# Overflow path of the mixture-of-experts layer: the unrolled expert and hidden-block loops become nested runtime loops inside the conditional

A Trainium2 kernel in Tile, reviewed for correctness before it was run.

## The reference

~~~python
import jax, jax.numpy as jnp
from jax import lax
import numpy as np
D_MODEL = 1024
BATCH = 1
SEQ = 256
DEPTH = 2
CHUNK = 64
N_MEM = 256
ROPE_THETA = 10000.0
LN_EPS = 1e-5
POOL_GROUPS = 4
POOL_GROUP_DIM = 128
POOL_WINDOWS = (2, 4, 8, 16)
POOL_WIDTH = POOL_GROUPS * POOL_GROUP_DIM
ATT_HEADS = 8
ATT_HEAD_DIM = 64
ATT_WIDTH = ATT_HEADS * ATT_HEAD_DIM
IDX_HEADS = 8
IDX_HEAD_DIM = 64
TOPK_MAX = 256
Q_BLOCK = 128
MEM_HEADS = 4
MEM_HEAD_DIM = 128
MEM_WIDTH = MEM_HEADS * MEM_HEAD_DIM
N_BRANCH = 3
BRANCH_WIDTH = 512
IN_WIDTHS = (POOL_WIDTH, ATT_WIDTH, ATT_WIDTH, ATT_WIDTH, IDX_HEADS * IDX_HEAD_DIM,
             IDX_HEAD_DIM, IDX_HEADS, MEM_WIDTH, N_BRANCH * D_MODEL)
D_IN = sum(IN_WIDTHS)
N_EXPERTS = 16
N_GROUPS = 4
EXPERTS_PER_GROUP = N_EXPERTS // N_GROUPS
TOP_K_EXPERTS = 2
GROUP_SCORE_TOPK = 2
D_EXPERT = 512
MOE_BLOCK = 128
DN_ALPHA = (2 * DEPTH) ** 0.25
DN_BETA = (8 * DEPTH) ** -0.25
kernel_name = 'hybrid_pool_dsa_mem_moe_deepnorm'
def layer_norm(x, g, b):
    xf = x.astype(jnp.float32)
    mu = jnp.mean(xf, axis=-1, keepdims=True)
    var = jnp.mean(jnp.square(xf - mu), axis=-1, keepdims=True)
    y = (xf - mu) * lax.rsqrt(var + LN_EPS) * g.astype(jnp.float32) + b.astype(jnp.float32)
    return y.astype(x.dtype)
def rotary(x, positions):
    half = x.shape[-1] // 2
    inv_freq = ROPE_THETA ** (-jnp.arange(half, dtype=jnp.float32) / half)
    ang = positions.astype(jnp.float32)[..., None] * inv_freq
    cos = jnp.cos(ang)[:, :, None, :]
    sin = jnp.sin(ang)[:, :, None, :]
    xf = x.astype(jnp.float32)
    x1, x2 = xf[..., :half], xf[..., half:]
    out = jnp.concatenate([x1 * cos - x2 * sin, x2 * cos + x1 * sin], axis=-1)
    return out.astype(x.dtype)
def pool_branch(u, pool_w, pool_scale):
    B, S, _ = u.shape
    u = u.reshape(B, S, POOL_GROUPS, POOL_GROUP_DIM)
    t = jnp.arange(S)
    outs = []
    for g, w in enumerate(POOL_WINDOWS):
        ug = u[:, :, g].astype(jnp.float32)
        cs = jnp.cumsum(ug, axis=1)
        lagged = jnp.pad(cs, ((0, 0), (w, 0), (0, 0)))[:, :S]
        cnt = jnp.minimum(t + 1, w).astype(jnp.float32)[None, :, None]
        outs.append((cs - lagged) / cnt - ug)
    d = jnp.stack(outs, axis=2).astype(u.dtype)
    mixed = jnp.einsum('bsgc,gce->bsge', d, pool_w).reshape(B, S, POOL_WIDTH)
    return mixed * pool_scale
def dsa_branch(q, k, v, iq, ik, iw, positions):
    B, S, _ = q.shape
    q = rotary(q.reshape(B, S, ATT_HEADS, ATT_HEAD_DIM), positions)
    k = rotary(k.reshape(B, S, ATT_HEADS, ATT_HEAD_DIM), positions)
    v = v.reshape(B, S, ATT_HEADS, ATT_HEAD_DIM)
    iq = rotary(iq.reshape(B, S, IDX_HEADS, IDX_HEAD_DIM), positions)
    ik = rotary(ik[:, :, None, :], positions)[:, :, 0]
    iw = iw * (IDX_HEADS ** -0.5)
    n_sel = min(TOPK_MAX, S // 4)
    nb = S // Q_BLOCK
    key_chunk = jnp.arange(S) // CHUNK
    def to_blocks(a):
        return a.reshape(B, nb, Q_BLOCK, *a.shape[2:]).swapaxes(0, 1)
    def attend_block(args):
        blk, qb, iqb, iwb = args
        t = blk * Q_BLOCK + jnp.arange(Q_BLOCK)
        q_chunk = t // CHUNK
        admissible = key_chunk[None, :] <= q_chunk[:, None]
        rel = jax.nn.relu(jnp.einsum('bqhd,bsd->bqhs', iqb, ik) * (IDX_HEAD_DIM ** -0.5))
        score = jnp.einsum('bqhs,bqh->bqs', rel, iwb).astype(jnp.float32)
        score = jnp.where(admissible[None], score, -jnp.inf)
        _, sel = lax.top_k(score, n_sel)
        valid = (sel // CHUNK) <= q_chunk[None, :, None]
        kg = jax.vmap(lambda kk, ii: kk[ii])(k, sel)
        vg = jax.vmap(lambda vv, ii: vv[ii])(v, sel)
        s = jnp.einsum('bqhd,bqkhd->bqhk', qb, kg).astype(jnp.float32) * (ATT_HEAD_DIM ** -0.5)
        s = jnp.where(valid[:, :, None, :], s, -jnp.inf)
        p = jax.nn.softmax(s, axis=-1).astype(vg.dtype)
        return jnp.einsum('bqhk,bqkhd->bqhd', p, vg)
    out = lax.map(attend_block, (jnp.arange(nb), to_blocks(q), to_blocks(iq), to_blocks(iw)))
    return out.swapaxes(0, 1).reshape(B, S, ATT_WIDTH)
def memory_branch(mq, mem, w_mem_kv):
    B, S, _ = mq.shape
    M = mem.shape[1]
    kv = jnp.einsum('bmd,de->bme', mem, w_mem_kv)
    mk, mv = jnp.split(kv, 2, axis=-1)
    mk = mk.reshape(B, M, MEM_HEADS, MEM_HEAD_DIM)
    mv = mv.reshape(B, M, MEM_HEADS, MEM_HEAD_DIM)
    q = mq.reshape(B, S, MEM_HEADS, MEM_HEAD_DIM)
    s = jnp.einsum('bshd,bmhd->bhsm', q, mk).astype(jnp.float32) * (MEM_HEAD_DIM ** -0.5)
    p = jax.nn.softmax(s, axis=-1).astype(mv.dtype)
    return jnp.einsum('bhsm,bmhd->bshd', p, mv).reshape(B, S, MEM_WIDTH)
def token_mixing(x, mem, positions, w_in, b_in, pool_w, pool_scale, w_mem_kv, w_br, w_out):
    B, S, D = x.shape
    proj = jnp.einsum('bsd,de->bse', x, w_in) + b_in
    split_points = np.cumsum(IN_WIDTHS)[:-1].tolist()
    u_pool, q, k, v, iq, ik, iw, mq, gate_logits = jnp.split(proj, split_points, axis=-1)
    gates = jax.nn.sigmoid(gate_logits.astype(jnp.float32)).astype(x.dtype).reshape(B, S, N_BRANCH, D)
    branches = (pool_branch(u_pool, pool_w, pool_scale),
                dsa_branch(q, k, v, iq, ik, iw, positions),
                memory_branch(mq, mem, w_mem_kv))
    merged = jnp.zeros_like(x)
    for n in range(N_BRANCH):
        merged = merged + gates[:, :, n] * jnp.einsum('bsc,cd->bsd', branches[n], w_br[n])
    return jnp.einsum('bsd,de->bse', merged, w_out)
def route(x2, w_router, router_bias):
    scores = jax.nn.sigmoid(jnp.einsum('nd,de->ne', x2, w_router).astype(jnp.float32))
    biased = scores + router_bias.astype(jnp.float32)
    grouped = biased.reshape(-1, N_GROUPS, EXPERTS_PER_GROUP)
    group_score = lax.top_k(grouped, GROUP_SCORE_TOPK)[0].sum(-1)
    best = jnp.argmax(group_score, axis=-1).astype(jnp.int32)
    within = jnp.take_along_axis(grouped, best[:, None, None], axis=1)[:, 0]
    _, local = lax.top_k(within, TOP_K_EXPERTS)
    expert_idx = (best[:, None] * EXPERTS_PER_GROUP + local).astype(jnp.int32)
    w = jnp.take_along_axis(scores, expert_idx, axis=1)
    w = w / jnp.sum(w, axis=-1, keepdims=True)
    return expert_idx, w
def moe(x2, w_router, router_bias, w1, w3, w2):
    N, D = x2.shape
    expert_idx, gate_w = route(x2, w_router, router_bias)
    n_assign = N * TOP_K_EXPERTS
    n_blk = -(-n_assign // MOE_BLOCK) + N_EXPERTS
    flat_e = expert_idx.reshape(-1)
    flat_tok = jnp.repeat(jnp.arange(N, dtype=jnp.int32), TOP_K_EXPERTS)
    flat_g = gate_w.reshape(-1).astype(x2.dtype)
    order = jnp.argsort(flat_e)
    e_sorted = flat_e[order]
    counts = jax.ops.segment_sum(jnp.ones_like(flat_e), flat_e, num_segments=N_EXPERTS)
    padded = ((counts + MOE_BLOCK - 1) // MOE_BLOCK) * MOE_BLOCK
    pad_end = jnp.cumsum(padded)
    pad_start = pad_end - padded
    start = jnp.cumsum(counts) - counts
    rank = jnp.arange(n_assign, dtype=jnp.int32) - start[e_sorted]
    dest = pad_start[e_sorted] + rank
    slot_tok = jnp.full((n_blk * MOE_BLOCK,), N, jnp.int32).at[dest].set(flat_tok[order])
    slot_gate = jnp.zeros((n_blk * MOE_BLOCK,), x2.dtype).at[dest].set(flat_g[order])
    blk_e = jnp.minimum(jnp.searchsorted(pad_end, jnp.arange(n_blk) * MOE_BLOCK, side='right'),
                        N_EXPERTS - 1).astype(jnp.int32)
    x_pad = jnp.concatenate([x2, jnp.zeros((1, D), x2.dtype)], axis=0)
    def run_block(args):
        e, toks = args
        xb = x_pad[toks]
        h = jax.nn.silu(xb @ w1[e]) * (xb @ w3[e])
        return h @ w2[e]
    yb = lax.map(run_block, (blk_e, slot_tok.reshape(n_blk, MOE_BLOCK)))
    y = yb.reshape(-1, D) * slot_gate[:, None]
    return jnp.zeros((N + 1, D), x2.dtype).at[slot_tok].add(y)[:N]
def setup_inputs(seed: int = 0) -> dict:
    key = jax.random.key(seed)
    ks = jax.random.split(key, 20)
    f32 = jnp.float32
    nrm = lambda k, shape, scale: jax.random.normal(k, shape, f32) * scale
    return {
        'x': nrm(ks[0], (BATCH, SEQ, D_MODEL), 1.0),
        'mem': nrm(ks[1], (BATCH, N_MEM, D_MODEL), 1.0),
        'positions': jnp.broadcast_to(jnp.arange(SEQ, dtype=jnp.int32)[None], (BATCH, SEQ)),
        'w_in': nrm(ks[2], (DEPTH, D_MODEL, D_IN), D_MODEL ** -0.5),
        'b_in': nrm(ks[3], (DEPTH, D_IN), 0.02),
        'pool_w': nrm(ks[4], (DEPTH, POOL_GROUPS, POOL_GROUP_DIM, POOL_GROUP_DIM), POOL_GROUP_DIM ** -0.5),
        'pool_scale': 1.0 + nrm(ks[5], (DEPTH, POOL_WIDTH), 0.02),
        'w_mem_kv': nrm(ks[6], (DEPTH, D_MODEL, 2 * MEM_WIDTH), D_MODEL ** -0.5),
        'w_br': nrm(ks[7], (DEPTH, N_BRANCH, BRANCH_WIDTH, D_MODEL), DN_BETA * BRANCH_WIDTH ** -0.5),
        'w_out': nrm(ks[8], (DEPTH, D_MODEL, D_MODEL), DN_BETA * D_MODEL ** -0.5),
        'ln1_g': 1.0 + nrm(ks[9], (DEPTH, D_MODEL), 0.02),
        'ln1_b': nrm(ks[10], (DEPTH, D_MODEL), 0.02),
        'w_router': nrm(ks[11], (D_MODEL, N_EXPERTS), D_MODEL ** -0.5),
        'router_bias': nrm(ks[12], (N_EXPERTS,), 0.01),
        'w1': nrm(ks[13], (DEPTH, N_EXPERTS, D_MODEL, D_EXPERT), D_MODEL ** -0.5),
        'w3': nrm(ks[14], (DEPTH, N_EXPERTS, D_MODEL, D_EXPERT), D_MODEL ** -0.5),
        'w2': nrm(ks[15], (DEPTH, N_EXPERTS, D_EXPERT, D_MODEL), DN_BETA * D_EXPERT ** -0.5),
        'ln2_g': 1.0 + nrm(ks[16], (DEPTH, D_MODEL), 0.02),
        'ln2_b': nrm(ks[17], (DEPTH, D_MODEL), 0.02),
    }
def reference(x, mem, positions, w_in, b_in, pool_w, pool_scale, w_mem_kv, w_br, w_out,
              ln1_g, ln1_b, w_router, router_bias, w1, w3, w2, ln2_g, ln2_b):
    B, S, D = x.shape
    for l in range(DEPTH):
        mix = token_mixing(x, mem, positions, w_in[l], b_in[l], pool_w[l], pool_scale[l],
                           w_mem_kv[l], w_br[l], w_out[l])
        x = layer_norm(DN_ALPHA * x + mix, ln1_g[l], ln1_b[l])
        ffn = moe(x.reshape(B * S, D), w_router, router_bias, w1[l], w3[l], w2[l]).reshape(B, S, D)
        x = layer_norm(DN_ALPHA * x + ffn, ln2_g[l], ln2_b[l])
    return x
_drawn_inputs = setup_inputs
def setup_inputs(seed=0):
    import zlib
    import numpy as np
    out = dict(_drawn_inputs(seed))
    spreads = {}
    factors = {'b_in': 3.962, 'pool_scale': 6.046}
    for name, (base, spread) in spreads.items():
        noise = np.random.default_rng([zlib.crc32(name.encode()), seed]).standard_normal(out[name].shape)
        drawn = base * np.exp(spread * noise) if base else spread * noise
        out[name] = __import__('jax').numpy.asarray(drawn.astype(out[name].dtype))
    for name, factor in factors.items():
        out[name] = (out[name] * factor).astype(out[name].dtype)
    return out
~~~

## The kernel before

This version passed the check below.

Parts that the change does not touch are left out, as marked.

~~~python
import math
from contextlib import ExitStack
import numpy as np
import concourse.bacc as _bacc
import concourse.bass as bass
import concourse.tile as tile
from concourse import mybir
from concourse.bass_utils import run_bass_kernel_spmd
F32 = mybir.dt.float32
F32R = mybir.dt.float32r
BF = mybir.dt.bfloat16
I32 = mybir.dt.int32
U32 = mybir.dt.uint32
AF = mybir.ActivationFunctionType
OP = mybir.AluOpType
AX = mybir.AxisListType
PSUM = bass.MemoryType.PSUM
D = 1024
T = 256
NL = 2
NE = 16
CAP = 64
HALF = CAP // 2
UNITS = ((0, 1), (2, 3), (4, 5, 6, 7), (8, 9), (10, 11), (12, 13), (14, 15))
NU = len(UNITS)
FIXED = 4
ALPHA = float((2 * NL) ** 0.25)
EPS = 1e-5
WINDOWS = (2, 4, 8, 16)
LOOK = 3
NSP = 4
BACK = 3.0
POLL = 3
TOL = 0.25
R9, R3, R10, R13, R14, R18, R20 = 9, 3, 14, 16, 16, 20, 23
BORD = 0, 2, 1
AFF = 0, 2
PRE = 1
ROPE = 2.0
RJ = 14, 8, 8
MKP = 24, 20, 12
MKJ = (5, 'w1'), (5, 'w3'), (6, 'w1')
KEEP = 1
EARLY = 2
POOLC = 352
C_ID, C_RK, C_I4, C_SGN, C_INVF, C_N = 0, 128, 192, 196, 197, 198
P_BC, P_PS, P_LN, P_RB, P_N = 0, 90, 98, 162, 178
L_WR, L_FIX, L_ONE, L_TRI, L_N = 0, 128, 192, 320, 448
B_IQ, B_Q, B_K, B_MQ, B_U, B_G, B_IKW, NB = 0, 4, 8, 12, 16, 20, 44, 45
class Clock:
    WAIT = 0.15
    SAME = {"P": 0.0, "V": 0.12, "A": 0.12, "G": 0.12}
# ... lines 53 to 132 left out
def body(tc, out, xT, xtok, memT, pos, cst, par, lay, pw, vb, lnr, wi, wik, wm, wb, wo, w1, w3, w2):
# ... lines 134 to 136 left out
    V, S, G, PE = (Engine(e, k, clk) for e, k in ((nc.vector, "V"), (nc.scalar, "A"), (nc.gpsimd, "G"), (nc.tensor, "P")))
    ctx.enter_context(tc.manual_schedule())
    cp = ctx.enter_context(tc.tile_pool(name="cp", bufs=1))
    slots = ctx.enter_context(tc.tile_pool(name="slots", bufs=1))
    sm = ctx.enter_context(tc.tile_pool(name="sm", bufs=2))
    ps = ctx.enter_context(tc.tile_pool(name="ps", bufs=2, space=PSUM))
    def pj(name):
        return clk.alloc("pj", 2, ps.tile([128, 512], F32, name=name, tag="pj", bufs=2))
    def at(name):
        return clk.alloc("at", 4, ps.tile([128, 512], F32, name=name, tag="at", bufs=4))
    def tr(name):
        return clk.alloc("tr", 2, ps.tile([128, 512], F32, name=name, tag="tr", bufs=2))
    NH = 27
# ... lines 150 to 164 left out
    def take(name, shape, dt=F32):
# ... lines 166 to 168 left out
        return slots.tile(shape, dt, name=name, tag=h)
    def again(slot, name, shape, dt=F32):
        return slots.tile(shape, dt, name=name, tag=held[slot])
# ... lines 172 to 219 left out
    def plan(l):
        def add(key, src, c):
            stream.append(((l,) + key, [128, src.shape[-1] // c, c], src.rearrange("p (k c) -> p k c", c=c)))
        pos_ = {"iq": 0, "q": 1, "k": 2, "v": 3, "mq": 4, "u": 5}
# ... lines 224 to 257 left out
    C = cp.tile([128, C_N], F32, name="C")
    P = cp.tile([128, P_N], F32, name="P")
    ident = C[:, C_ID:C_ID + 128]
    tri = cp.tile([128, 128], BF, name="tri")
    ones = cp.tile([128, 128], BF, name="ones")
    half = cp.tile([128, 2], F32, name="half")
    gs8 = cp.tile([128, 2, 8], F32, name="gs8")
    Z = {}
# ... lines 266 to 276 left out
    flags = {}
    def run_chains(force=False):
        moved = True
        while moved:
# ... lines 281 to 363 left out
    class Late:
        def __getitem__(self, i):
# ... lines 366 to 370 left out
            return X["x"][i]
    def unit_cm(l, nm, i, c, x, evac, m=128, last=False):
        ck = get(l, nm, i)
        def fn(h, lo):
# ... lines 375 to 420 left out
    def rstd_of(mv, meanwhile=()):
# ... lines 422 to 425 left out
        ve = sm.tile([128, 2], F32, name="ve", tag="ve")
        y = sm.tile([128, 2], F32, name="yn", tag="yn")
        z = sm.tile([128, 2], F32, name="zn", tag="zn")
        V.tensor_scalar(ve, mv[:, :, 1], EPS, None, op0=OP.add)
        G.tensor_tensor(y, ve, half[:, 0:2], op=OP.pow)
        v2 = sm.tile([128, 2], F32, name="v2", tag="ve")
# ... lines 432 to 443 left out
    def row_pairs(nm, lhs, rhs, i):
        K = 128 * (i + 1)
# ... lines 446 to 517 left out
    for hf in range(2):
        ks = slice(4 * hf, 4 * hf + 4)
        nc.sync.dma_start(xraw[:, ks], xv[:, ks])
        nc.sync.dma_start(ck[:, ks], src[:, ks])
    live[key] = ck
    nxt[0] = 1
# ... lines 524 to 532 left out
    rc = cp.tile([128, 2], F32, name="rc")
# ... lines 534 to 542 left out
    x0 = [take("x_" + a, [128, 8, 256], F32R) for a in "hl"]
    w0 = again("sp0", "wsp", [128, 2, 8, 128], F32R)
    nsplit[0] = 1
    for hf in range(2):
        for q in range(2 * hf, 2 * hf + 2):
            qs = slice(2 * q, 2 * q + 2)
            S.copy(x0[0][:, qs], xraw[:, qs])
            V.tensor_tensor(x0[1][:, qs], xraw[:, qs], x0[0][:, qs].bitcast(F32), op=OP.subtract)
        ks = slice(4 * hf, 4 * hf + 4)
        S.copy(w0[:, 0, ks], ck[:, ks, 0:128])
        V.tensor_tensor(w0[:, 1, ks], ck[:, ks, 0:128], w0[:, 0, ks].bitcast(F32), op=OP.subtract)
    X = {"x": x0}
# ... lines 555 to 557 left out
    def load_layer(l, rope):
# ... lines 559 to 564 left out
        nc.sync.dma_start(Z["aux"][:, 1024:1536],
                            bass.AP(tensor=vb.tensor, offset=vb.offset + l * 512, ap=[[0, 128], [1, 512]]))
        nc.sync.dma_start(Z["aux"][:, 1536:2048], pw[l])
        if l == 0:
# ... lines 569 to 573 left out
    for l in range(NL):
# ... lines 575 to 602 left out
        iw = sm.tile([128, 2, 8], F32, name="iw", tag="iw", bufs=1)
        bmask = [aux[:, 512 + 256 * i:768 + 256 * i] for i in range(2)]
        def c_index():
# ... lines 606 to 610 left out
            for a in (0, 64):
                V.tensor_copy(ikt[a:a + 64, 0], ikw[0:64])
                V.tensor_copy(ikt[a:a + 32, 1], ikw[32:64])
                V.tensor_copy(ikt[a + 32:a + 64, 1], ikw[0:32])
            yield rdy(ikw, bank="tr")
            p = tr("iwt")
            for i in range(2):
                PE.transpose(p[:, i * 8:(i + 1) * 8], ikw[64:72, i * 128:(i + 1) * 128], ident[64:72, 64:72])
            V.tensor_scalar(iw, p[:, 0:16].rearrange("p (i h) -> p i h", h=8), 8.0 ** -0.5, 0.125,
                            op0=OP.mult, op1=OP.mult)
# ... lines 621 to 624 left out
            for i in range(2):
                K = 128 * (i + 1)
# ... lines 627 to 646 left out
                for r in range(8):
                    m8 = sm.tile([128, 8], F32, name="m8", tag="m8")
# ... lines 649 to 667 left out
        def c_att():
# ... lines 669 to 671 left out
            for i in range(2):
                K = 128 * (i + 1)
                nk = i + 1
                mx = sm.tile([128, 8], F32, name="mx", tag="mx")
                nm = sm.tile([128, 8], F32, name="nm", tag="nm")
                su = sm.tile([128, 8], F32, name="su", tag="su")
# ... lines 678 to 703 left out
                for h in range(0, 8, nh_):
                    yield rdy(pp[:, h:h + nh_], bank="tr")
                    p = tr("ptr")
                    for a in range(nh_):
                        for b in range(nk):
                            o = (a * nk + b) * 128
                            PE.transpose(p[:, o:o + 128], pp[:, h + a, b * 128:(b + 1) * 128], ident)
                    yield rdy(p, e="A")
                    S.copy(pTv[:, h:h + nh_].rearrange("p h b t -> p (h b t)"), p)
                for hp in range(4):
                    yield rdy(pTv[:, 2 * hp:2 * hp + 2], bank="tr")
                    p = tr("av")
                    for b in range(nk):
                        for a in range(2):
                            h = 2 * hp + a
                            PE.matmul(p[a * 64:a * 64 + 64, 0:128], vv[:, b, h * 64:(h + 1) * 64], pTv[:, h, b],
                                      start=b == 0, stop=b == nk - 1)
                    ts_ = slice(i * 128, (i + 1) * 128)
                    yield rdy(p, e="A")
                    S.copy(dsa[:, 0, hp, ts_], p[:, 0:128])
# ... lines 724 to 727 left out
        def c_mem():
# ... lines 729 to 737 left out
            for i in range(2):
                ts_ = slice(i * 128, (i + 1) * 128)
                mx = sm.tile([128, 4], F32, name="mmx", tag="mmx")
                nm = sm.tile([128, 4], F32, name="mnm", tag="mnm")
                su = sm.tile([128, 4], F32, name="msu", tag="msu")
                for h2 in range(2):
                    yield rdy(mq, mk, bank="at")
                    p = at("ms").rearrange("p (a k) -> p a k", k=256)
                    for a in range(2):
                        h = 2 * h2 + a
                        PE.matmul(p[:, a], mq[:, h, ts_], mk[:, h], start=True, stop=True)
                    hs = slice(2 * h2, 2 * h2 + 2)
                    yield rdy(p, e="V")
                    V.tensor_reduce(mx[:, hs], p, axis=AX.X, op=OP.max)
# ... lines 752 to 761 left out
                for h in range(0, 4, 2):
                    yield rdy(pp[:, h:h + 2], bank="tr")
                    p = tr("mtr")
                    for a in range(2):
                        for b in range(2):
                            o = (2 * a + b) * 128
                            PE.transpose(p[:, o:o + 128], pp[:, h + a, b * 128:(b + 1) * 128], ident)
                    yield rdy(p, e="A")
                    S.copy(pTv[:, h:h + 2].rearrange("p h b t -> p (h b t)"), p)
                for h in range(4):
                    yield rdy(pTv[:, h], bank="tr")
                    p = tr("mav")
                    for b in range(2):
                        PE.matmul(p[:, 0:128], mvv[:, b, h * 128:(h + 1) * 128], pTv[:, h, b], start=b == 0, stop=b == 1)
# ... lines 776 to 781 left out
        def c_pool():
# ... lines 783 to 801 left out
            for g in range(4):
                yield rdy(u[:, g], bank="tr")
                p = tr("pm")[:, 0:256]
                PE.matmul(p, pwt[:, g], u[:, g], start=True, stop=True)
                o = P_PS + l * 4 + g
# ... lines 807 to 813 left out
        wc = sm.tile([128, 32], F32, name="wc", tag="wc", bufs=1)
        def c_router():
# ... lines 816 to 823 left out
            V.tensor_reduce(ws[:, 16:32], t.rearrange("p k e -> p e k"), axis=AX.X, op=OP.add)
            yield rdy(ws, bank="tr")
            p = tr("wc")
            PE.matmul(p[:, 0:32], aux2[:, 1536 + L_ONE:1536 + L_ONE + 128], ws, start=True, stop=True)
            yield rdy(p, e="V")
# ... lines 829 to 877 left out
        names = ("pl", "dsa", "memo")
        for at_, n in enumerate(BORD):
            settle(("pl", "att", "memo")[n])
            if at_ == 2:
                settle()
            for u in range(4):
                ck = get(l, "wb", 2 * at_ + u // 2)
                def fb(h, lo, at_=at_, n=n, u=u):
# ... lines 886 to 888 left out
                    if at_ == 2 and u % 2 == 0:
                        mg.append(take(f"mg_{u // 2}", [128, 2, 4, 256], F32R))
                        ring(R14)
                    p = (pj if u % 2 else tr)("wb").rearrange("p (a t) -> p a t", t=256)
                    for a in range(2):
                        for k in range(4):
                            cs = slice(a * 128, (a + 1) * 128)
                            mm3(p[:, a], h[:, k, cs], lo[:, k, cs], E[names[n]][:, 0, k], E[names[n]][:, 1, k], k == 0, k == 3)
                    cs = slice(2 * u, 2 * u + 2)
                    m, t = gt[BORD[0]][:, cs], gt[n][:, cs]
                    V.scalar_tensor_tensor(t, t, 1.0, p, op0=OP.add, op1=OP.mult)
                    if at_:
                        V.tensor_tensor(m, m, t, op=OP.add)
                    if at_ == 2:
                        def fin():
                            ms = slice(2 * (u % 2), 2 * (u % 2) + 2)
                            h, lo = mg[u // 2][:, 0, ms], mg[u // 2][:, 1, ms]
                            S.activation(h, m, AF.Copy, scale=0.5)
# ... lines 907 to 913 left out
        st = sm.tile([128, 2, 4, 6], F32, name="st", tag="st", bufs=1)
        mv = sm.tile([128, 2, 2], F32, name="mvar", tag="mvar")
# ... lines 916 to 918 left out
        def router_last(i):
            nT = aux2[:, 0:512].rearrange("p (k t) -> p k t", t=256)
            p = tr("xtr")
            for kk in range(2):
                PE.transpose(p[:, kk * 128:kk * 128 + 128], xt[:, i, (6 + kk) * 128:(7 + kk) * 128], ident)
            S.copy(nT[:, :, i * 128:(i + 1) * 128], p[:, 0:256].rearrange("p (k t) -> p k t", t=128))
            def go():
                for k in (6, 7):
                    PE.matmul(lg[i], nT[:, k - 6, i * 128:(i + 1) * 128], wrg[:, k], start=False, stop=k == 7)
            return go
        def router(g):
            def go():
                nT = aux2[:, 512 * (g % 3):512 * (g % 3) + 512].rearrange("p (k t) -> p k t", t=256)
                if g < 3:
                    yield rdy(xt[:, :, g * 256:(g + 1) * 256], bank="tr")
                p = tr("xtr")
                for i in range(2):
                    for kk in range(2):
                        k = 2 * g + kk
                        PE.transpose(p[:, kk * 256 + i * 128:kk * 256 + (i + 1) * 128],
                                     xt[:, i, k * 128:(k + 1) * 128], ident)
                if g < 3:
                    yield rdy(p, e="A")
# ... lines 942 to 950 left out
        for g, kq in ((0, 0), (1, 0), (0, 1), (1, 1), (2, 0), (2, 1), (3, 0), (3, 1)):
            ck = get(l, "wo", g)
            def fo(h, lo, g=g, kq=kq):
# ... lines 954 to 957 left out
                if (g, kq) == (1, 0):
                    S.activation(sm.tile([128, 2], F32, name="sgm", tag="zn"), half, AF.Sigmoid)
                if kq == 0:
                    po[g] = [at("wo") for _ in range(2)]
                for i in range(2):
                    p = po[g][i][:, 0:256]
                    for kk in range(4):
                        k = 4 * kq + kk
                        ts_ = slice(i * 128, (i + 1) * 128)
                        mm3(p, mg[kq][:, 0, kk, ts_], mg[kq][:, 1, kk, ts_], h[:, kk], lo[:, kk], k == 0, k == 7)
                        if (g, kq, i, kk) == (3, 1, 1, EARLY):
# ... lines 969 to 988 left out
        nm = sm.tile([128, 2], F32, name="nmean", tag="mnm")
        nb = sm.tile([128, 2], F32, name="nb", tag="msu")
        lt = sm.tile([128, 2, 16], F32, name="lt", tag="r_a", bufs=1)
        def centred(i):
            return lambda: V.scalar_tensor_tensor(lt[:, i], wc[:, 0:16], nm[:, i:i + 1], lg[i], op0=OP.mult, op1=OP.add)
        y = rstd_of(mv, (lambda: V.tensor_scalar(nm, mv[:, :, 0], -1.0, None, op0=OP.mult), centred(0), centred(1)))
        nh = [take("nh_h", [128, 2, D], F32R), take("nh_l", [128, 2, D], F32R)]
        warm(50)
        def rt(shape, name, dt=F32, tag=None):
            return sm.tile(shape, dt, name=name, tag=tag or "r_" + name, bufs=1)
# ... lines 999 to 1003 left out
        for i, h in ((0, 0), (1, 0), (0, 1), (1, 1)):
            cs = slice(h * 512, (h + 1) * 512)
            for dst in (nh[0], xt) if h == 0 else (nh[0],):
                S.activation(dst[:, i, cs], xt[:, i, cs], AF.Identity, bias=nb[:, i:i + 1], scale=y[:, i:i + 1])
# ... lines 1008 to 1018 left out
        t1 = sm.tile([128, 8], F32, name="t1", tag="m8")
        t2 = sm.tile([128, 8], F32, name="t2", tag="mx")
# ... lines 1021 to 1029 left out
        ne = sm.tile([128, 2, 4], F32, name="ne", tag="su")
        V.tensor_tensor(ne, bc1(C[:, C_I4:C_I4 + 4], 2), ix[:, :, 0:1].broadcast_to([128, 2, 4]), op=OP.not_equal)
        val = rt([128, 2, 16], "val")
        V.scalar_tensor_tensor(val.rearrange("p i (g e) -> p (i g) e", e=4), bcl(ne.rearrange("p i g -> p (i g)"), 4), -1.0e30,
# ... lines 1034 to 1041 left out
        V.tensor_scalar(mb, val, float(np.float32(2.0e38)), None, op0=OP.is_equal)
        rk = tr("rk")
        PE.matmul(rk[:, 0:16], tri, mb[:, 0], start=True, stop=True)
        PE.matmul(rk[:, 16:32], ones, mb[:, 0], start=True, stop=False)
        PE.matmul(rk[:, 16:32], tri, mb[:, 1], start=False, stop=True)
        PE.matmul(rk[:, 32:48], ones, mb[:, 0], start=True, stop=False)
        PE.matmul(rk[:, 32:48], ones, mb[:, 1], start=False, stop=True)
        rkv = rk[:, 0:48].rearrange("p (i e) -> p i e", e=16)
        rkm = rt([128, 2, 16], "rkm", tag="r_a")
        V.scalar_tensor_tensor(rkm, mb, -1024.0, rkv[:, 0:2], op0=OP.mult, op1=OP.add)
        xg = again("xg", "xg", [128, 8, 256])
        gsl = sm.tile([128, 8], F32, name="gsl", tag="nm")
        Gt = rt([128, 2, 16], "Gt", tag="r_val")
        Go = rt([128, 2, 16], "Go")
        Gs = []
        fl = rt([1, 1], "fl", I32)
        PT, PQ = {}, {}
        pq0 = sm.tile([128, 2, 256], F32R, name="Pq", tag="pq", bufs=1)
# ... lines 1060 to 1064 left out
        def onehot(qd):
            Pq = PQ[qd] = slot() if qd else pq0.rearrange("p i (a t) -> p (i a) t", t=128)[:, 0:2]
            for jj, u in enumerate(groups[qd]):
                ne_, e0 = len(UNITS[u]), UNITS[u][0]
                r = 128 // ne_
                src = rkmP if e0 >= FIXED else rkm
                for i in range(2):
                    V.tensor_tensor(Pq[:, i, jj * 128:jj * 128 + 128].rearrange("p (e r) -> p e r", r=r),
                                    bc1(C[:, C_RK:C_RK + r], ne_), bcl(src[:, i, e0:e0 + ne_], r), op=OP.is_equal)
        def gather(qd, banks, c0=0, c1=8):
            Pq = PQ[qd]
# ... lines 1076 to 1086 left out
        def gates_moe():
            tmp = sco
            V.tensor_tensor(tmp, mb, sco, op=OP.mult)
            ws = sm.tile([128, 2], F32, name="ws", tag="zn")
# ... lines 1091 to 1096 left out
            V.tensor_copy(Gs[0][:, :, 0], GtP)
            V.tensor_tensor(Gs[0][:, :, 1], GtP, Gs[0][:, :, 0].bitcast(F32), op=OP.subtract)
            V.memset(isq[:, 0:FIXED], 0.0)
            V.tensor_scalar(isq[:, FIXED:], place, 4.0, float(HALF), op0=OP.is_lt, op1=OP.mult)
            V.tensor_tensor(r2, rkv, bc1(isq, 3), op=OP.add)
            V.scalar_tensor_tensor(Go, r2[:, 0:2], float(CAP), Gt, op0=OP.is_ge, op1=OP.mult)
            cm = sm.tile([128, 1], F32, name="cm", tag="ve")
            V.tensor_reduce(cm, r2[:, 2], axis=AX.X, op=OP.max)
            V.tensor_scalar(fl, cm[0:1], float(CAP), None, op0=OP.is_gt)
        def slot_gates(qd):
            Pq = PQ[qd]
            p = pj("gs")
            us_ = groups[qd]
            for jj in range(len(us_)):
                for i in range(2):
                    PE.matmul(p[:, jj * 32:(jj + 1) * 32], Pq[:, i, jj * 128:(jj + 1) * 128],
                              Gs[0][:, i].rearrange("p h e -> p (h e)"), start=i == 0, stop=i == 1)
            for jj, u in enumerate(us_):
                n = 128 // len(UNITS[u])
                for a, e in enumerate(UNITS[u]):
                    r, o = slice(n * a, n * a + n), jj * 32 + e
                    V.tensor_reduce(gsl[r, u:u + 1], p[r, o:o + 17:16], axis=AX.X, op=OP.add)
        def placement(qd):
            Pq = PQ.pop(qd)
            p = tr("pt")
            nj = len(groups[qd])
            for jj in range(nj):
                for i in range(2):
                    PE.transpose(p[:, jj * 256 + i * 128:jj * 256 + (i + 1) * 128],
                                 Pq[:, i, jj * 128:(jj + 1) * 128].bitcast(F32), ident)
            t = slot() if qd else pq0[:, 1:2]
            V.tensor_copy(t, p[:, 0:256 * nj].rearrange("p (j t) -> p j t", t=256))
            PT[qd] = t
        def overflow(acc):
            v_ = nc.values_load(fl[0:1, 0:1], min_val=0, max_val=1)
            with tc.If(v_ > 0):
                xo = again("nh_h", "xo", [128, 8, 256])
                for k in range(8):
                    p = tr("oxt")
                    for i in range(2):
                        PE.transpose(p[:, i * 128:(i + 1) * 128], xt[:, i, k * 128:(k + 1) * 128], ident)
                    if k < 4:
                        V.tensor_copy(xo[:, k], p[:, 0:256])
                    else:
                        V.tensor_scalar(xo[:, k], p[:, 0:256], ln_col(l, 0, k), ln_col(l, 1, k), op0=OP.mult, op1=OP.add)
                for e in range(NE):
                    for f in range(4):
                        wt = again("nh_l", "wt", [128, 2, 8, 128])
                        fs = slice(f * 128, (f + 1) * 128)
                        for i, w in enumerate((w1, w3)):
                            nc.gpsimd.dma_start(wt[:, i], w[l, e].rearrange("p (k c) -> p k c", c=512)[:, :, fs])
                        ph = [tr("oh1"), tr("oh3")]
                        for w in range(2):
                            for k in range(8):
                                PE.matmul(ph[w][:, 0:256], wt[:, w, k], xo[:, k], start=k == 0, stop=k == 7)
                        w2t = again("nh_l", "w2t", [128, 1280])
                        ht = w2t[:, 1024:1280]
                        S.activation(ht, ph[0][:, 0:256], AF.Silu)
                        V.tensor_tensor(ht, ht, ph[1][:, 0:256], op=OP.mult)
                        for i in range(2):
                            PE.transpose(ph[0][:, 256 + i * 128:384 + i * 128], Go[:, i, e:e + 1].broadcast_to([128, 128]), ident)
                        V.tensor_tensor(ht, ht, ph[0][:, 256:512], op=OP.mult)
                        nc.gpsimd.dma_start(w2t[:, 0:1024], w2[l, e, :, 1024 * f:1024 * f + 1024])
                        for i in range(2):
                            for hf in range(2):
                                PE.matmul(acc[i][hf], ht[:, i * 128:(i + 1) * 128], w2t[:, hf * 512:(hf + 1) * 512],
                                          start=False, stop=False)
        acc = []
        def jj_of(u):
            return (u + 1) % 2 if u else 0
        def combine(j, yt, hf):
            if not acc:
                acc.extend([at("acc"), at("acc")] for _ in range(2))
            for i in range(2):
                for hl in range(2):
                    PE.matmul(acc[i][hf], PT[(j + 1) // 2][:, jj_of(j), i * 128:(i + 1) * 128], yt[:, hl],
                              start=j == 0 and hl == 0, stop=j == NU - 2 and hl == 1)
                if j == NU - 2:
                    xs = xt[:, i, hf * 512:hf * 512 + 512]
                    V.scalar_tensor_tensor(xs, xs, ALPHA, acc[i][hf], op0=OP.mult, op1=OP.add)
        def combine_last(yt, a, b, off=0):
            for i in range(2):
                p = at("cb")[:, 0:b - a]
                sel = PT[3][:, 1, i * 128:(i + 1) * 128]
                if yt.dtype == F32:
                    PE.matmul(p, sel.bitcast(F32), yt[:, 0, a - off:b - off], start=True, stop=True)
                else:
                    for hl in range(2):
                        PE.matmul(p, sel, yt[:, hl, a:b], start=hl == 0, stop=hl == 1)
                V.tensor_tensor(xt[:, i, a:b], xt[:, i, a:b], p, op=OP.add)
        def scaled(j, yt, p, a, b):
            S.activation(yt[:, 0, a:b], p, AF.Copy, scale=gsl[:, j:j + 1])
            if yt.dtype == F32R:
                V.scalar_tensor_tensor(yt[:, 1, a:b], p, gsl[:, j:j + 1], yt[:, 0, a:b].bitcast(F32),
                                       op0=OP.mult, op1=OP.subtract)
        def stats(a, b):
            for q in range(a // 256, b // 256):
                for i in range(2):
                    V.bn_stats(st2[:, i, q], xt[:, i, q * 256:q * 256 + 256])
        def early_mem(j, nm):
            if l + 1 == NL:
                return
            if (j, nm) == (MKJ[0][0] - 1, "w1"):
                ring(RJ[0])
            if (j, nm) == MKJ[0]:
                ring(RJ[1])
                mem = split_x(get(l + 1, "memraw", 0), "mem")
                done(l + 1, "memraw", 0)
                ahead.update(begin_layer(l + 1), mem=mem)
            for i in range(2):
                if (j, nm) == MKJ[i + 1]:
                    mk_units(l + 1, ahead["mem"], ahead["mkv"], (i,))
# ... lines 1209 to 1212 left out
        held["hs"] = held.pop("xt")
        hst = again("hs", "hs", [128, 2048])
        sil, hid = hst[:, 0:512], hst[:, 512:1024]
        room = [1024]
# ... lines 1217 to 1221 left out
        ND = NE - FIXED
        key, place, eid, isq = piece(ND), piece(ND), piece(ND).bitcast(I32), piece(NE)
        less, sel, rkmP, GtP, r2 = piece(ND, ND), piece(ND, ND), piece(2, NE), piece(2, NE), piece(3, NE)
        prod = piece(2 * ND * ND)
        number = C[:, C_RK + FIXED:C_RK + NE]
        def reordered(out, src):
            v = prod.rearrange("p (i c e) -> p i c e", i=2, c=ND)
            V.tensor_tensor(v, sel.rearrange("p (o c) e -> p o c e", o=1).broadcast_to([128, 2, ND, ND]),
                            src[:, :, FIXED:].rearrange("p i (o e) -> p i o e", o=1).broadcast_to([128, 2, ND, ND]), op=OP.mult)
            V.tensor_reduce(out[:, :, FIXED:], v, axis=AX.X, op=OP.add)
        V.scalar_tensor_tensor(key, rkv[:, 2, FIXED:], float(NE), number, op0=OP.mult, op1=OP.add)
        V.tensor_tensor(less, bc1(key, ND), bcl(key, ND), op=OP.is_lt)
        V.tensor_reduce(place, less, axis=AX.X, op=OP.add)
# ... lines 1235 to 1242 left out
        for j in range(NU):
            qd, jj, ex = (j + 1) // 2, jj_of(j), UNITS[j]
            w_ = 128 // len(ex)
            if j == NU - 1:
                st2 = sm.tile([128, 2, 4, 6], F32, name="st2", tag="st", bufs=1)
            if j == NU - 2:
                xt = again("xt", "xt", [128, 2, D])
                for hf in range(2):
                    for i in range(2):
                        hs_ = slice(hf * 512, hf * 512 + 512)
                        G.tensor_tensor(xt[:, i, hs_], nh[0][:, i, hs_].bitcast(F32), nh[1][:, i, hs_].bitcast(F32), op=OP.add)
            def affine(hf, w):
# ... lines 1255 to 1260 left out
            early = l + 1 < NL and j == NU - 1
            for nm in ("w1", "w3"):
                early_mem(j, nm)
                p = tr("h" + nm)
                for q in range(4):
                    for kk in range(2):
# ... lines 1267 to 1271 left out
                    for b in range(len(ex) // 2):
                        if j == 0 and nm == "w1" and q == 3:
                            done_as("yt", l, nm, j, q)
                            yt = again("yt", "yt", [128, 4, 512], F32R)
                            ppt.extend(yt[:, i].rearrange("p (i t) -> p i t", t=256) for i in (2, 3))
                            ppt.append(ppt.pop(0))
                        else:
                            done(l, nm, j, q * len(ex) // 2 + b)
                    if q % 2 and queue and (j < NU - 1 or len(queue) > KEEP):
                        step()
                    if nm == "w3" and j >= NU - 2 and q in AFF:
                        affine(j - (NU - 2), AFF.index(q))
                    if j == 0 and nm == "w1" and q < 2:
                        gather(0, (at, at), 3 * q + 3, min(3 * q + 6, 8))
                        if q:
# ... lines 1287 to 1289 left out
                hp[nm] = p
                if nm == "w1":
                    S.activation(sil, p, AF.Silu)
                    if j == 0:
                        onehot(1)
                    if prev is not None:
                        combine(prev[0], yt, 0)
                        scaled(prev[0], yt, prev[1], 0, 512)
            V.tensor_tensor(sil, sil, hp["w3"], op=OP.mult)
            if prev is not None:
                combine(prev[0], yt, 1)
            def rest():
# ... lines 1302 to 1306 left out
                if j == groups[qd][-1] and qd < 3:
                    gather(qd + 1, (tr, pj))
            if early:
                rest()
            if j == NU - 1:
                free("xg")
                if early:
# ... lines 1314 to 1316 left out
                    chain(load_layer(l + 1, rope))
            p = tr("ht")
            for f in range(4):
                PE.transpose(p[:, f * 128:(f + 1) * 128], sil[:, f * 128:(f + 1) * 128], ident)
            S.copy(hid[:, 0:256], p[:, 0:256])
            V.tensor_copy(hid[:, 256:512], p[:, 256:512])
# ... lines 1323 to 1330 left out
            if j < NU - 1:
                yp = [pj("y"), pj("y")]
                for f in range(4):
                    for hf in range(2):
                        for a in range(len(ex)):
                            PE.matmul(yp[hf][a * w_:(a + 1) * w_], hT[:, f, a * w_:(a + 1) * w_],
                                      get(l, "w2", j, f * len(ex) // 2 + a // 2)[:, a % 2, 0, hf * 512:(hf + 1) * 512],
                                      start=f == 0, stop=f == 3)
                    for b in range(len(ex) // 2):
                        if j == NU - 3 and f == 3:
                            done_as("xt", l, "w2", j, f)
                        else:
                            done(l, "w2", j, f * len(ex) // 2 + b)
                scaled(j, yt, yp[0], 0, 512)
                prev = (j, yp[1])
                if j == NU - 2:
                    overflow(acc)
                    ring(NH if l + 1 == NL else RJ[2])
                    if l + 1 == NL:
                        held["gb"] = held.pop("nh_h")
                    else:
                        free("nh_h")
                    free("nh_l")
                if "gb" in held:
                    assert nxt[0] == len(stream)
                    gb = load_gb(l, 2, again("gb", "gb", [128, 2, D]))
                continue
            pieces = [(0, 512), (512, 768)] + ([(768, 896), (896, 1024)] if tail else [(768, 1024)])
            for n, (lo_, hi_) in enumerate(pieces):
                p = (tr if n >= 2 else pj)("y")[:, 0:hi_ - lo_]
                for f in range(4):
                    q = f // 2 if n == 0 else min(n, 2) + 1
                    for a in range(2):
                        w = get(l, "w2", j, q)
                        if n == 0:
                            w = w[:, 4 * a + 2 * (f % 2):4 * a + 2 * (f % 2) + 2].rearrange("p k c -> p (k c)")
# ... lines 1367 to 1371 left out
                    if f % 2 == 1 and n == 0 or f == 3 and n and hi_ % 256 == 0:
                        done(l, "w2", j, q)
                if n < 2 or not tail:
                    scaled(j, y7, p, lo_, hi_)
# ... lines 1376 to 1386 left out
        mv2 = sm.tile([128, 2, 2], F32, name="mvar2", tag="mvar")
        nb2 = sm.tile([128, 2], F32, name="nb2", tag="msu")
# ... lines 1389 to 1394 left out
        if l + 1 < NL:
            def next_x(l=l, y7=y7):
# ... lines 1397 to 1408 left out
                def parts(k):
                    qs = slice(k - 1, k + 1)
                    S.copy(hi[:, qs], xr[:, qs])
                    V.tensor_tensor(lo[:, qs], xr[:, qs], hi[:, qs].bitcast(F32), op=OP.subtract)
                for k2 in range(4):
                    yield rdy(xt, bank="at")
                    p = at("xtr").rearrange("p (k t) -> p k t", t=256)
                    for kk in range(2):
                        for i in range(2):
                            k = 2 * k2 + kk
                            PE.transpose(p[:, kk, i * 128:(i + 1) * 128], xt[:, i, k * 128:(k + 1) * 128], ident)
                    k = 2 * k2
                    S.activation(xr[:, k], p[:, 0], AF.Identity, bias=ln_col(l, 3, k), scale=ln_col(l, 2, k))
# ... lines 1422 to 1435 left out
        else:
# ... lines 1437 to 1439 left out
            def block(i, hf, a=0, b=512):
                cs = slice(hf * 512 + a, hf * 512 + b)
                return xt[:, i, cs], gb[:, 0, cs], gb[:, 1, cs]
            def store(i, hf, a=0, b=512):
# ... lines 1444 to 1487 left out
def layer_constants(w_router):
# ... lines 1489 to 1491 left out
    t = np.arange(16)
    for g, w in enumerate(WINDOWS):
        c[:, L_FIX + 16 * g:L_FIX + 16 * g + 16] = (np.float32(w) / np.minimum(t + 1, w).astype(np.float32))
    c[:, L_ONE:L_ONE + 128] = 1.0
# ... lines 1496 to 1499 left out
def kernel(x, mem, positions, w_in, b_in, pool_w, pool_scale, w_mem_kv, w_br, w_out, ln1_g, ln1_b,
           w_router, router_bias, w1, w3, w2, ln2_g, ln2_b):
    A = lambda a: np.asarray(a)
    x, mem, w_in, b_in = A(x), A(mem), A(w_in), A(b_in)
    w_mem_kv, w_br, w_out, w1, w3, w2 = A(w_mem_kv), A(w_br), A(w_out), A(w1), A(w3), A(w2)
    segs = {"iq": 2048, "q": 512, "k": 1024, "v": 1536, "mq": 2632, "u": 0}
    starts = [segs[n] + 256 * i for n in ("iq", "q", "k", "v", "mq", "u") for i in range(2)]
# ... lines 1507 to 1514 left out
    for l in range(NL):
        cols = [2048, 512, 1024, 2632, 0] + [3144 + 512 * i for i in range(6)]
        for i, s in enumerate(cols):
            par[:, P_BC + l * NB + 4 * i:P_BC + l * NB + 4 * i + 4] = b_in[l, s:s + 512].reshape(4, 128).T
        par[0:72, P_BC + l * NB + B_IKW] = b_in[l, 2560:2632]
        par[:, P_PS + 4 * l:P_PS + 4 * l + 4] = A(pool_scale)[l].reshape(4, 128).T
        for w, g in enumerate((ln1_g, ln1_b, ln2_g, ln2_b)):
            o = P_LN + (l * 4 + w) * 8
            par[:, o:o + 8] = A(g)[l].reshape(8, 128).T
# ... lines 1524 to 1534 left out
    arr["wo"] = np.stack([np.stack([kmajor(w_out[l][:, s:s + 256]) for s in range(0, D, 256)]) for l in range(NL)])
    for n, w in (("w1", w1), ("w3", w3), ("w2", w2)):
        arr[n] = np.stack([np.stack([kmajor(w[l][e]) for e in range(NE)]) for l in range(NL)])
    nc = _bacc.Bacc("TRN2", target_bir_lowering=False, num_devices=1, dynamic_dma_scratch_size=2048)
    aps = {n: nc.dram_tensor(n, a.shape, mybir.dt.from_np(a.dtype), kind="ExternalInput").ap() for n, a in arr.items()}
    o = nc.dram_tensor("out_0_dram", (1, T, D), F32, kind="ExternalOutput").ap()
    with tile.TileContext(nc) as tc:
        body(tc, o, **aps)
    r = run_bass_kernel_spmd(nc, [arr], core_ids=[0])
    return r.results[0]["out_0_dram"]
~~~

## The change

When an expert receives more tokens than its slots, a conditional block recomputes every expert densely and adds the overflow tokens' share to the output accumulators. The change replaces the 64 unrolled copies of that block (16 experts by 4 hidden blocks, per layer) with one body under two nested `tc.For_i` loops. Weights are addressed with register slices of DRAM, and the expert's gate column is first copied into a small tile so that the transposes read a fixed address. The arithmetic should stay the same while the instruction stream becomes much shorter.

~~~diff
--- before.py
+++ after.py
@@ -1138,30 +1138,32 @@
                     if k < 4:
                         V.tensor_copy(xo[:, k], p[:, 0:256])
                     else:
                         V.tensor_scalar(xo[:, k], p[:, 0:256], ln_col(l, 0, k), ln_col(l, 1, k), op0=OP.mult, op1=OP.add)
-                for e in range(NE):
-                    for f in range(4):
-                        wt = again("nh_l", "wt", [128, 2, 8, 128])
-                        fs = slice(f * 128, (f + 1) * 128)
-                        for i, w in enumerate((w1, w3)):
-                            nc.gpsimd.dma_start(wt[:, i], w[l, e].rearrange("p (k c) -> p k c", c=512)[:, :, fs])
-                        ph = [tr("oh1"), tr("oh3")]
-                        for w in range(2):
-                            for k in range(8):
-                                PE.matmul(ph[w][:, 0:256], wt[:, w, k], xo[:, k], start=k == 0, stop=k == 7)
-                        w2t = again("nh_l", "w2t", [128, 1280])
-                        ht = w2t[:, 1024:1280]
-                        S.activation(ht, ph[0][:, 0:256], AF.Silu)
-                        V.tensor_tensor(ht, ht, ph[1][:, 0:256], op=OP.mult)
-                        for i in range(2):
-                            PE.transpose(ph[0][:, 256 + i * 128:384 + i * 128], Go[:, i, e:e + 1].broadcast_to([128, 128]), ident)
-                        V.tensor_tensor(ht, ht, ph[0][:, 256:512], op=OP.mult)
-                        nc.gpsimd.dma_start(w2t[:, 0:1024], w2[l, e, :, 1024 * f:1024 * f + 1024])
-                        for i in range(2):
-                            for hf in range(2):
-                                PE.matmul(acc[i][hf], ht[:, i * 128:(i + 1) * 128], w2t[:, hf * 512:(hf + 1) * 512],
-                                          start=False, stop=False)
+                with tc.For_i(0, NE) as e, tc.For_i(0, 4) as f:
+                    wt = again("nh_l", "wt", [128, 2, 8, 128])
+                    for i, w in enumerate((w1, w3)):
+                        src = w[l].rearrange("e p (k f c) -> e p k f c", f=4, c=128)[bass.ds(e, 1), :, :, bass.ds(f, 1)]
+                        nc.gpsimd.dma_start(wt[:, i], src.rearrange("e p k f c -> p (e k) (f c)"))
+                    ph = [tr("oh1"), tr("oh3")]
+                    for w in range(2):
+                        for k in range(8):
+                            PE.matmul(ph[w][:, 0:256], wt[:, w, k], xo[:, k], start=k == 0, stop=k == 7)
+                    w2t = again("nh_l", "w2t", [128, 1280])
+                    ht = w2t[:, 1024:1280]
+                    S.activation(ht, ph[0][:, 0:256], AF.Silu)
+                    V.tensor_tensor(ht, ht, ph[1][:, 0:256], op=OP.mult)
+                    ge = sm.tile([128, 2], F32, name="ge", tag="ve")
+                    V.tensor_copy(ge, Go[:, :, bass.ds(e, 1)].rearrange("p i o -> p (i o)"))
+                    for i in range(2):
+                        PE.transpose(ph[0][:, 256 + i * 128:384 + i * 128], ge[:, i:i + 1].broadcast_to([128, 128]), ident)
+                    V.tensor_tensor(ht, ht, ph[0][:, 256:512], op=OP.mult)
+                    src = w2[l].rearrange("e p (f c) -> e p f c", f=4)[bass.ds(e, 1), :, bass.ds(f, 1)]
+                    nc.gpsimd.dma_start(w2t[:, 0:1024], src.rearrange("e p f c -> p (e f c)"))
+                    for i in range(2):
+                        for hf in range(2):
+                            PE.matmul(acc[i][hf], ht[:, i * 128:(i + 1) * 128], w2t[:, hf * 512:(hf + 1) * 512],
+                                      start=False, stop=False)
         acc = []
         def jj_of(u):
             return (u + 1) % 2 if u else 0
         def combine(j, yt, hf):
~~~

## The check

The check is the build for the chip, then a run in the instruction-level simulator with its race detector on. The run must end, and the outputs must be finite and agree with the reference within bounds. The ways it can end:

A. it passes
B. a data race: two accesses to the same memory (SBUF, PSUM or DRAM) that nothing orders, a PSUM bank conflict among them
C. a semaphore race: a wait that different increments can meet, or an increment or clear that is not ordered with a wait and can change what the wait sees
D. deadlock or hang: instructions wait on each other for ever, whether the build finds the cycle, the simulator stops, or the run times out
E. NaN or inf turns up in an output or on the way
F. wrong values: finite, but they differ from the reference by more than the check allows
G. a read of memory that was never written or still holds another tile's data, or an access out of bounds
H. the build refuses the kernel: no space, an operand or instruction that the hardware rules do not allow, or a check of the builder such as low-precision accumulation
I. the chip stops the program with an error

## The review, before the run

**Builder acceptance of the new forms (least trusted).** Three merges join a size-1 dynamic dimension with another.
- In `"e p k f c -> p (e k) (f c)"`, e has step 128*4096 = 524288 and count 1, while k spans 8*512 = 4096.
- In `"e p f c -> p (e f c)"`, e steps 524288 over a run of 1024.
- In `Go[:, :, bass.ds(e, 1)].rearrange("p i o -> p (i o)")`, i has step 16 and o has count 1.

A merge that demands outer step = inner step * count would refuse all three. One that drops unit dimensions gives [128, 8, 128], [128, 1024] and [128, 2], which match the destinations.

`tc.For_i(0, NE)` relies on a default step. `V.tensor_copy(ge, Go[...])` passes a register-offset operand through the kernel's own `Engine`/`Clock` wrapper. That wrapper appears to track sub-ranges (`rdy(pp[:, h:h + 2], ...)`), and its code is not shown. No shown line closes these points.

**`nh_l` slot.** `wt` is written by two gpsimd DMAs and read by 16 matmuls. `w2t` then takes the same single-buffer slot. Within a trip this is the old order.
- Across trips, the next `wt` DMA must follow the last `acc` matmul reading `w2t`. The loop's back edge is a drain plus an all-engine barrier, and every DMA of the trip has a consumer in the trip, so none is left in flight.
- The earlier holder `nh[1]` is last read by `G.tensor_tensor(xt[...], nh[0]..., nh[1]...)`, before `overflow(acc)`. Safe.

**`nh_h` slot.** `xo` is written before the loops and only read inside them. Safe.

**PSUM `tr`.** `ph` takes both banks in each trip, as before. Matmuls fill columns 0:256 and transposes fill 256:512. The transposes follow completed sums in that bank, so cleared written-bits do no harm. Reuse in the next trip is behind the barrier.

**PSUM `acc`.** Four banks were opened with `start=j == 0 and hl == 0`. The loop adds with `start=False`, and the closing combine for `NU - 2` comes later. `ph` lies in other banks, so no `start` clears the bits of `acc`. 64 trips add the same 64 terms in the same order.

**`ge`.** It is [128, 2] F32 with tag `ve`, two slots of that size. The copy writes it fully before the transposes read it. The previous user `cm` is finished once `fl` is computed.

**Indices.** The old column was `k*512 + f*128 + c`, and the split `(k f c)` with f=4, c=128 gives the same. The old w2 range `1024*f : 1024*f+1024` equals `(f c)` with c=1024. Maxima e=15 and f=3 stay inside. `Go` column e is unchanged.

**Semaphores and control flow.** There are three software-queue DMAs per trip, 48 increments, and the back edge resets the counts between two barriers. Prefetches issued on `nc.sync` before the conditional may still be in flight. Tile must settle them before the back edge resets the counts and reconcile both branches at exit. That is its task, but a reset loop inside an untaken `If` is less common ground. All five engines must reach the branch; `values_load` names no engine subset.

**Descriptors.** With `dynamic_dma_scratch_size=2048`, each weight DMA still has 128*8 = 1024 runs, about 64 per engine plus completion. That is the same shape as in the passing version.

**Emission order.** If the wrapped calls advance `Clock`, one trip is counted instead of 64, so chains after layer 0 may be emitted in another order. Tile still tracks the dependencies, and the tag limits are unchanged. A slot deadlock is possible but unlikely.

**Numerics.** The operands and F32 types are the same. The gate copy is exact.

The data flow is equivalent and each trip is fenced. The remaining doubt is whether the builder and the wrapper accept the register-sliced operands.

Chances: A 0.62, B 0.03, C 0.05, D 0.05, E 0.01, F 0.03, G 0.03, H 0.17, I 0.01.

Forecast: A.

## The result

The version passed the check. It also gave the right result on a Trainium2 chip.

## Why

**Register-sliced operands.** The build accepted every new form: `bass.ds(e, 1)` and `bass.ds(f, 1)` on DRAM, the merges `"p (e k) (f c)"` and `"p (e f c)"`, the register column of `Go`, and `tc.For_i(0, NE)` without a step. The addresses can be checked on paper. A w1 row of 4096 elements splits as k=8, f=4, c=128, so element k, f, c sits at `k*512 + f*128 + c`, which is the old `fs` column. For w2 the offset is `f*1024 + c`, the old `1024 * f:1024 * f+1024`. Writing `(f k c)` in place of `(k f c)` would keep the shape and load wrong columns, giving finite wrong values whenever the branch runs.

**The `nh_l` slot.** `wt` and `w2t` share one buffer. Within a trip, Tile makes the first `w2t` write wait for the matmuls that read `wt`. Across trips, the next `wt` transfers would overwrite `w2t` while the four `acc` matmuls read it. The default back edge drains the engines and puts a barrier there. All three transfers of a trip are consumed in that trip, so none is in flight at the edge.

**`xo`.** It is filled before the loops from `again("nh_h", ...)`, and the body only reads it. Had `wt` been taken from `nh_h`, it would have needed the slot of `xo`, which the matmuls that read `wt` also read.

**Accumulators.** The group in `acc` is opened by `start=j == 0 and hl == 0`, and its last matmul belongs to unit `NU - 2`, which is combined after `overflow(acc)`. The loop's matmuls use `start=False`, so each of the 16 * 4 = 64 trips adds. `start=True` would have cleared the written-bits of the bank and replaced the sum. The tensor engine's first-matmul flags on `ph` touch only the two `tr` banks, and the Trainium skill's page on PSUM limits such a clear to the bank written.

**`ph[0]`.** Columns 0:256 are finished before the transposes write 256:512 of the same bank. The `S.activation` with `AF.Silu` reads the first half and the last vector multiplication on `ht` reads the second, both within the trip.

**The gate column.** `V.tensor_copy(ge, Go[...])` writes all of a [128, 2] tile before either transpose reads it. `ge` takes tag `ve`, whose two slots are already sized for [128, 2] tiles, so the pool does not grow. `Go` is not rewritten in the loop.

**Not settled.** The body sits under `tc.If(v_ > 0)`, and `fl` is set only when some adjusted count exceeds `CAP`, that is 64. There are 256 tokens with two experts each, so 512 assignments over 16 experts, a mean of 32. No shown run says whether any layer took the branch. If none did, the passes prove that the kernel builds, that an untaken block leaves the rest intact, and that the overall result is right on the inputs run. The 64 trips would then rest on the reading above, and no run with forced overflow is shown. The code of the `Engine` and `Clock` wrapper is left out, so how it treats the register offset is known only from the build's acceptance. No time is shown either, so any gain from the shorter stream is not measured.

## On a chip

A simulator pass leaves real transfer timing open: the Trainium skill's DMA page says that data has surely landed only at the full semaphore count, so the loop depends on the generated waits being complete on silicon. The Trainium2 run gave the right result, but nothing shown says that the overflow branch was taken there.

## The review in hindsight

The forecast was right. The main step for the loop itself was the cross-trip one: "The loop's back edge is a drain plus an all-engine barrier, and every DMA of the trip has a consumer in the trip, so none is left in flight." On paper it closed the dangerous reuse, and the unchanged `start=False` sums and the index split covered the values; the pass confirms these for the loop only if the branch was taken. The largest doubt, the merges of size-1 register dimensions, was fairly placed, since no shown line could settle it and only the build did.

Two flaws are real. The review mentions an untaken `If` but never asks whether the check's inputs take the branch, which bounds how much a pass can say about the loop: `fl` needs an adjusted count above 64 (the raw count, plus `HALF` = 32 for the experts with `place` below 4) where the mean raw count is 32. And "each weight DMA still has 128*8 = 1024 runs" fits only the w1 and w3 loads; the w2 load has 128 contiguous runs of 1024 elements.

## What to carry to other kernels

When unrolled code becomes a runtime loop, check each single-buffer tile across the back edge. Recompute the sliced addresses as numbers, because a swapped dimension order can keep the shape. Keep `start` flags off accumulators that were opened outside the loop. Where the loop sits under a data-dependent branch, find out whether the test inputs take it before reading a pass as proof of the body.
